# A change to a kernel

A Trainium2 kernel in raw Bass. Each change is traced through the code before it is run; then its result is given, and at the end why.

## The inputs

From the reference program:

~~~python
D_MODEL = 1024
BATCH = 1
SEQ = 1024
DEPTH = 2
DEC_BATCH = 8
DEC_SEQ = 16
PAST_LEN = 128
CHUNK = 64
N_A_LAYERS = DEPTH // 2
N_B_LAYERS = DEPTH - N_A_LAYERS
RET_HEADS = 4
RET_DK = D_MODEL // RET_HEADS
RET_DV = 2 * RET_DK
RET_QK_W = RET_HEADS * RET_DK
RET_VW = RET_HEADS * RET_DV
RET_IN = 2 * RET_QK_W + 2 * RET_VW
ROPE_BASE = 10000.0
FOX_HEADS = 8
FOX_KV_HEADS = 4
FOX_GROUP = FOX_HEADS // FOX_KV_HEADS
FOX_DH = 128
FOX_W = FOX_HEADS * FOX_DH
FOX_IN = 2 * FOX_W
KV_W = FOX_KV_HEADS * FOX_DH
KV_OUT = 2 * KV_W + FOX_HEADS
Q_BLOCK = 128
EPS = 1e-6
kernel_name = 'yoco_retention_fox_streaming_step'
F32 = jnp.float32
_drawn_inputs = setup_inputs
def setup_inputs(seed: int = 0) -> dict:
    key = jax.random.key(seed)
    ks = jax.random.split(key, 32)
    D = D_MODEL
    nrm = jax.random.normal
    s_d = D ** -0.5
    return {
        'x_prompt': nrm(ks[0], (BATCH, SEQ, D), F32),
        'x_sample': nrm(ks[1], (DEC_BATCH, DEC_SEQ, D), F32),
        'state_ret': 0.05 * nrm(ks[2], (N_A_LAYERS, DEC_BATCH, RET_HEADS, RET_DK, RET_DV), F32),
        'cache_k': nrm(ks[3], (DEC_BATCH, PAST_LEN, FOX_KV_HEADS, FOX_DH), F32),
        'cache_v': nrm(ks[4], (DEC_BATCH, PAST_LEN, FOX_KV_HEADS, FOX_DH), F32),
        'cache_logf': jax.nn.log_sigmoid(2.0 + nrm(ks[5], (DEC_BATCH, PAST_LEN, FOX_HEADS), F32)),
        'c_prompt': nrm(ks[6], (BATCH, D), F32),
        'c_sample': nrm(ks[7], (DEC_BATCH, D), F32),
        'a_norm_g': 1.0 + 0.02 * nrm(ks[8], (N_A_LAYERS, D), F32),
        'a_ada_w': 0.5 * s_d * nrm(ks[9], (N_A_LAYERS, D, 3 * D), F32),
        'a_ada_b': 0.02 * nrm(ks[10], (N_A_LAYERS, 3 * D), F32),
        'a_w_in': s_d * nrm(ks[11], (N_A_LAYERS, D, RET_IN), F32),
        'a_gn_g': 1.0 + 0.02 * nrm(ks[12], (N_A_LAYERS, RET_VW), F32),
        'a_w_out': (RET_VW ** -0.5) * nrm(ks[13], (N_A_LAYERS, RET_VW, D), F32),
        'kv_norm_g': 1.0 + 0.02 * nrm(ks[14], (D,), F32),
        'kv_ada_w': 0.5 * s_d * nrm(ks[15], (D, 2 * D), F32),
        'kv_ada_b': 0.02 * nrm(ks[16], (2 * D,), F32),
        'kv_w': s_d * nrm(ks[17], (D, KV_OUT), F32),
        'kv_fb': 2.0 + 0.1 * nrm(ks[18], (FOX_HEADS,), F32),
        'k_norm_g': 1.0 + 0.02 * nrm(ks[19], (FOX_DH,), F32),
        'b_norm_g': 1.0 + 0.02 * nrm(ks[20], (N_B_LAYERS, D), F32),
        'b_ada_w': 0.5 * s_d * nrm(ks[21], (N_B_LAYERS, D, 3 * D), F32),
        'b_ada_b': 0.02 * nrm(ks[22], (N_B_LAYERS, 3 * D), F32),
        'b_w_in': s_d * nrm(ks[23], (N_B_LAYERS, D, FOX_IN), F32),
        'b_q_norm_g': 1.0 + 0.02 * nrm(ks[24], (N_B_LAYERS, FOX_DH), F32),
        'b_w_out': (FOX_W ** -0.5) * nrm(ks[25], (N_B_LAYERS, FOX_W, D), F32),
    }
def setup_inputs(seed=0):
    import zlib
    import numpy as np
    out = dict(_drawn_inputs(seed))
    spreads = {}
    factors = {'cache_logf': 6.835,
     'a_gn_g': 8.0,
     'kv_norm_g': 2.98,
     'k_norm_g': 2.89,
     'b_norm_g': 8.0,
     'b_ada_b': 7.695,
     'b_q_norm_g': 8.0}
    for name, (base, spread) in spreads.items():
        noise = np.random.default_rng([zlib.crc32(name.encode()), seed]).standard_normal(out[name].shape)
        drawn = base * np.exp(spread * noise) if base else spread * noise
        out[name] = __import__('jax').numpy.asarray(drawn.astype(out[name].dtype))
    for name, factor in factors.items():
        out[name] = (out[name] * factor).astype(out[name].dtype)
    return out
~~~

## The kernel

This version passes the check below. Parts that the changes do not touch are left out, as marked.

~~~python
from contextlib import ExitStack, contextmanager
import numpy as np
import concourse.bass as bass
from concourse import mybir
F32 = mybir.dt.float32
F32R = mybir.dt.float32r
ALU = mybir.AluOpType
ACT = mybir.ActivationFunctionType
AX = mybir.AxisListType
P = 128
D = 1024
SEQ = 1024
# ... lines 13 to 15 left out
PT = SEQ // P
RH, DK, DV = 4, 256, 512
VW = RH * DV
FH, KVH, DH = 8, 4, 128
KT = D // P
CW = 512
# ... lines 22 to 25 left out
NEG = -1.0e30
ROPE_BASE = 10000.0
BR = 32
def tables():
# ... lines 30 to 58 left out
    mask = np.where(i[None, :] <= i[:, None], 0, NEG)
# ... lines 60 to 63 left out
    sel_group = np.zeros((FH, KVH, P))
    for kv in range(KVH):
        sel_group[2 * kv + row_g, kv, i] = 1
    mask_s, own_s = np.zeros((P, 2, P)), np.zeros((P, 2, P))
    for r in range(2):
        b = 4 * r + row_j
        ok = (i[None, :] // DEC_SEQ == b[:, None]) & (loc[None, :] <= row_q[:, None])
        mask_s[:, r] = np.where(ok, 0, NEG)
        own_s[:, r] = i[None, :] == (b * DEC_SEQ + row_q)[:, None]
    t = dict(ident=np.eye(P), cos=np.cos(ang), sin=np.sin(ang), intra=intra, intra_s=intra_s,
             qdec=qdec, qdec_s=qdec_s, kdec=kdec, kdec_s=kdec_s, cdec=cdec, cdec_s=cdec_s,
             sel_gate=sel_gate, sel_bias=sel_bias, mask=mask, sel_head=sel_head, sel_group=sel_group,
# ... lines 76 to 119 left out
def load_chunk(pr, sp, weight, chunk, first):
    with sp.Fori(first, SUBS // 2) as j:
# ... lines 122 to 127 left out
def columns(w, row0, c0):
    def pieces(raw, r):
        return [(raw[:, k], w[bass.ds(r + row0 + k * P, P), c0:c0 + CW]) for k in range(KS)]
# ... lines 131 to 136 left out
def split_hi(pr, act, chunk, slot, sub, gain=None):
# ... lines 138 to 141 left out
    for i in range(KS):
        k = sub * KS + i
        ins = act.activation(pr.w_hi[:, slot, k, :], pr.raw[:, sub % 2, i], ACT.Copy, scale=gain[:, k:k + 1])
# ... lines 145 to 156 left out
def modulation(pr, dve, m, t):
# ... lines 158 to 160 left out
    for jj in range(2):
        for c in range(4):
            ins = dve.tensor_scalar(pr.mod_a[m][:, 4 * jj + c, :], t[:, 2 + jj, c, 0:DEC_BATCH + 1], 1.0, pr.norm_g[:, m, 4 * jj + c:4 * jj + c + 1], ALU.add, ALU.mult)
    return ins
def condition(pr, x, x_rows, weight):
# ... lines 166 to 168 left out
    with ExitStack() as ctx:
        sb = lambda n, s, dt=F32: ctx.enter_context(nc.sbuf_tensor(n, s, dt))
        ps = lambda n, s: ctx.enter_context(nc.psum_tensor(n, s, F32))
# ... lines 172 to 175 left out
        bias = sb("ada_bias", [P, CW])
# ... lines 177 to 205 left out
        def _(pool):
            pool.memset(c_rows[:, :], 0.0).then_inc(c_ready, 1)
            pool.memset(bias[:, :], 0.0).then_inc(b_zero, 1)
            pool.wait_ge(b_zero, 1)
            for j in range(4):
                pool.dma_start(bias[BR * j:BR * j + 9, :], dr["a_ada_b"][0:1, j * CW:(j + 1) * CW].to_broadcast([9, CW])).then_inc(b_landed, 16)
# ... lines 212 to 216 left out
        def _(act):
# ... lines 218 to 221 left out
            for t in range(TILES):
# ... lines 223 to 226 left out
                act.activation(squares[:, t % 2], xv[:, t], ACT.Square, accum_out=stat[:, 0, t:t + 1]).then_inc(sq_done, 1)
# ... lines 228 to 247 left out
        def _(dve):
# ... lines 249 to 255 left out
            dve.tensor_tensor(rows[:, :], ps_ada[:, :], bias[:, :], ALU.add).then_inc(rows_ready, 1)
# ... lines 257 to 261 left out
            dve.tensor_scalar(stat[:, 1, :], stat[:, 0, :], 1.0 / D, EPS, ALU.mult, ALU.add).then_inc(me_done, 1)
            dve.wait_ge(rt_done, 1)
            dve.reciprocal(pr.rstd[:, :], stat[:, 2, :])
def project(pr, name, source, norm, mod, groups, chunk0, after, forget=False, gate_layer=None, residual=None, gain=None, sums=False, rows_here=None, side=False, after_gain=None):
    nc, dr = pr.nc, pr.dram
    with ExitStack() as ctx:
        sb = lambda n, s, dt=F32: ctx.enter_context(nc.sbuf_tensor(f"{name}_{n}", s, dt))
        ps = lambda n, s: ctx.enter_context(nc.psum_tensor(f"{name}_{n}", s, F32))
# ... lines 270 to 348 left out
        c0 = chunk0
        tile0 = 0
        used = [0, 0, 0, 0]
        for g in groups:
            g["c0"], g["tile0"], g["used"] = c0, tile0, list(used)
            g["tiles"] = 12 if g["kind"] == "rotary" else TILES
            g["per_slot"] = [3, 3, 3, 3] if g["kind"] == "rotary" else [3, 3, 3, 0]
            c0 += 2 * g["pairs"]
# ... lines 357 to 366 left out
        def pairs(eng, g, body):
# ... lines 368 to 372 left out
            if i1 > i0:
                with eng.Fori(i0, i1) as i:
# ... lines 375 to 381 left out
        def _(sp):
# ... lines 383 to 398 left out
            def side_load(c):
                for e in range(2):
                    k = 2 * (c % 4) + e
                    halves = [(dr["a_ada_w"], 4 * CW), (dr["b_ada_w"], 4 * CW)] if c < 4 else [(dr[("kv_ada_w", "b_ada_w")[c // 4 - 1]], h * 2 * CW) for h in range(2)]
                    for h, (w, c0) in enumerate(halves):
                        sp.dma_start(side_w[e][:, 2 * h:2 * h + 2], w[k * P:(k + 1) * P, c0:c0 + 2 * CW].rearrange("p (j c) -> p j c", j=2)).then_inc(side_landed[e], 16)
# ... lines 405 to 418 left out
        def _(pool):
# ... lines 420 to 429 left out
            for g in groups:
                def body(i, s, stop, head, g=g):
# ... lines 432 to 476 left out
        def _(act):
# ... lines 478 to 490 left out
            def squares(n):
# ... lines 492 to 494 left out
                act.activation(ht[:, 0, 0:CW], ost[:, n % 3, :], ACT.Square, accum_out=half_sums[:, n:n + 1]).then_inc(sq_done, 1)
            for g in groups:
                def body(i, s, stop, head, g=g):
                    c = g["c0"] + 2 * i + s
# ... lines 499 to 501 left out
                    if forget and s == 1:
                        act.wait_ge(z_ready, 1)
                        act.activation(f_abs[:, :], f_abs[:, :], ACT.Exp, scale=-1.0).then_inc(e_done, 1)
                        act.wait_ge(e_done, 1)
                        act.activation(f_abs[:, :], f_abs[:, :], ACT.Ln, bias=1.0).then_inc(e_done, 1)
# ... lines 507 to 510 left out
                    for t in range(g["tiles"]):
# ... lines 512 to 514 left out
                        if k in ("copy", "silu"):
                            act.wait_ge(stored[slot], 16 * (g["used"][slot] + 1 + seen[slot]) + (2 * i + s) * 16 * g["per_slot"][slot])
                            seen[slot] += 1
                            act.activation(ost[:, slot, :], ps_o[:, bank(g, t, head), :], ACT.Silu if k == "silu" else ACT.Copy).then_inc(evac, 1)
                        else:
# ... lines 520 to 523 left out
                            act.copy(stage[:, slot, 0:width], ps_o[:, bank(g, t, head), 0:width]).then_inc(evac, 1)
                        if sums:
                            squared = s * TILES + t if not head or t >= AHEAD else t - 2
# ... lines 527 to 529 left out
                        if head and t in early:
                            split_hi(pr, act, c + 1, 1 - s, early.index(t))
                        if k == "norm":
                            roots.append(g["post0"] + (2 * i + s) * TILES + t)
                            while len(roots) > (2 if head and t < g["tiles"] - 1 else 0):
                                act.wait_ge(root_in, roots.pop(0) + 1)
                                act.activation(small[:, 0, 2, :], small[:, 0, 1, :], ACT.Sqrt).then_inc(root_out, 1)
                        if not head and t % 2 and t < 2 * SUBS and not stop:
# ... lines 538 to 544 left out
        def _(pe):
# ... lines 546 to 619 left out
            for r, g in enumerate(groups):
                if side and r:
                    side_start(r)
                def body(i, s, stop, head, g=g, r=r):
                    c = g["c0"] + 2 * i + s
                    base = g["tile0"] + (2 * i + s) * g["tiles"]
                    pe.wait_ge(pr.raw_split, SUBS * c + SUBS + 2)
                    for t in range(AHEAD if head else 0, g["tiles"]):
                        pe.wait_ge(evac, base + t + (1 if g["kind"] == "rotary" else 2))
                        for k in range(KT):
                            products(g, s, t, k, head)
                        if side and t == g["tiles"] - 4:
                            if head:
# ... lines 633 to 640 left out
        def _(dve):
# ... lines 642 to 648 left out
            def modulated(d):
# ... lines 650 to 660 left out
                dve.tensor_scalar(z[:, 0:2 * NB3].rearrange("p (a c) -> p a c", a=2), src[:, 0:2, 0:NB3], A[:, d, DEC_BATCH:], B[:, d, DEC_BATCH:], ALU.mult, ALU.add)
                dve.tensor_scalar(z[:, 2 * NB3:SEQ], src[:, 2, 0:SEQ - 2 * NB3], A[:, d, DEC_BATCH:], B[:, d, DEC_BATCH:], ALU.mult, ALU.add)
                dve.wait_ge(dve_own, d + 1)
                dve.tensor_tensor(smp, smp, per[1], ALU.add).then_inc(ht_ready, 1)
# ... lines 665 to 684 left out
            def forget_gates():
# ... lines 686 to 688 left out
                fc.link(dve.tensor_scalar(f_sb[:, :], f_sb[:, :], f_bias[:, 0:1], None, ALU.add))
# ... lines 690 to 697 left out
            for g in groups:
# ... lines 699 to 701 left out
                def body(i, s, stop, head, g=g, k=k, per_chunk=per_chunk, start=start, nn=norm_no):
                    if g.get("plain") == s:
                        k, per_chunk = "copy", 0
                    c = g["c0"] + 2 * i + s
# ... lines 706 to 714 left out
                    for t in range(g["tiles"]):
                        slot = t % 3
                        if head and t in early:
                            split_lo(pr, dve, c + 1, 1 - s, early.index(t))
                        if k == "rotary" and t % 2:
# ... lines 720 to 732 left out
                            chain.link(dve.tensor_tensor(ost[:, t % 4, 0:NB3], a, b, ALU.add))
                            dve.sem_inc(posted, 1)
                        elif k == "norm":
# ... lines 736 to 740 left out
                            chain.link(dve.tensor_reduce(small[:, 0, 0, :], tmp[:, 0, :].rearrange("p (h c) -> p h c", h=4), AX.X, ALU.add))
                            n = g["post0"] + (2 * i + s) * TILES + t
                            dve.tensor_scalar(small[:, 0, 1, :], small[:, 0, 0, :], 1.0 / DH, EPS, ALU.mult, ALU.add).then_inc(root_in, 1)
# ... lines 744 to 750 left out
                            if g["scale"] != 1.0:
                                chain.link(dve.scalar_tensor_tensor(os, t4, g["scale"], gb, ALU.mult, ALU.mult))
# ... lines 753 to 755 left out
                        elif k == "residual":
# ... lines 757 to 765 left out
                            dve.tensor_tensor(ost[:, slot, :], tmp[:, t % 2, :], rin[:, t % 3], ALU.add).then_inc(posted, 1)
                        if not head and t % 2 and t < 2 * SUBS and not stop:
# ... lines 768 to 787 left out
            if sums:
                dve.wait_ge(sq_done, 2 * TILES)
                chain.link(dve.tensor_tensor(stat[:, 0, :], half_sums[:, 0:TILES], half_sums[:, TILES:2 * TILES], ALU.add))
                dve.tensor_scalar(stat[:, 1, :], stat[:, 0, :], 1.0 / D, EPS, ALU.mult, ALU.add).then_inc(me_done, 1)
                dve.wait_ge(rt_done, 1)
                dve.reciprocal(pr.rstd[:, :], stat[:, 2, :])
def middle(pr, x_rows, weights, after):
# ... lines 795 to 801 left out
    with ExitStack() as ctx:
        sb = lambda n, s, dt=F32: ctx.enter_context(nc.sbuf_tensor(f"mid_{n}", s, dt))
        ps = lambda n, s: ctx.enter_context(nc.psum_tensor(f"mid_{n}", s, F32))
# ... lines 805 to 953 left out
        def _(act):
# ... lines 955 to 962 left out
            def scaled_rows(i):
                t = i % T
                act.wait_ge(turned, i - 1)
                act.activation(rows[:, i % 2], x1[:, t], ACT.Copy, scale=stat[:, 2, t:t + 1]).then_inc(xs_ready, 1)
            high(0)
            high(1)
            for n in range(N):
# ... lines 970 to 977 left out
                if kinds[j] == "residual" and j >= 2:
                    act.wait_ge(added, n + 1)
                    act.activation(tmp[:, :], x1[:, t, (j % 2) * CW:(j % 2 + 1) * CW], ACT.Square, scale=D ** -0.5, accum_out=half_sums[:, j - 2, t:t + 1]).then_inc(squared, 1)
# ... lines 981 to 1008 left out
                if n == 5 * T + 1:
                    act.wait_ge(f_own, 6)
                    act.activation(f_abs[:, :], f_abs[:, :], ACT.Exp, scale=-1.0).then_inc(f_exp, 1)
                    act.wait_ge(f_exp, 1)
                    act.activation(f_abs[:, :], f_abs[:, :], ACT.Ln, bias=1.0).then_inc(f_exp, 1)
# ... lines 1014 to 1018 left out
        def _(pool):
            def shift(i):
# ... lines 1021 to 1023 left out
                if t < PT:
                    ins = pool.tensor_tensor(z[:, :, :], z[:, :, :], B[:, :, DEC_BATCH:].to_broadcast([P, KT, P]), ALU.add)
                else:
                    z4 = z[:, :, :].rearrange("p k (b q) -> p k b q", q=DEC_SEQ)
                    ins = pool.tensor_tensor(z4, z4, B[:, :, 0:DEC_BATCH].rearrange("p k (b o) -> p k b o", o=1).to_broadcast([P, KT, DEC_BATCH, DEC_SEQ]), ALU.add)
                ins.then_inc(shifted, 1)
            pool.memset(wf_parts[:, :].bitcast(F32), 0.0).then_inc(wf_clear, 1)
            for n in range(N):
                j, t = divmod(n, T)
                if kinds[j] == "residual":
# ... lines 1034 to 1037 left out
                    pool.tensor_tensor(x1[:, t, cols], x1[:, t, cols], tmp[:, :], ALU.add).then_inc(added, 1)
# ... lines 1039 to 1055 left out
        def _(dve):
# ... lines 1057 to 1061 left out
            def scale(i):
# ... lines 1063 to 1072 left out
            def forget_rows():
                dve.wait_ge(f_done, 1)
                for b in range(3):
                    rows_of = slice(b * BR, b * BR + FH)
                    dve.tensor_scalar(f_sb[rows_of, :], ps_t[rows_of, b // 2, b % 2, 0:NB3], f_bias[rows_of, 0:1], None, ALU.add).then_inc(f_own, 1)
# ... lines 1078 to 1091 left out
            for n in range(N):
# ... lines 1093 to 1103 left out
                if i is not None:
                    low(i) if i < 2 * T else scale(i)
                if t % 2 and t < 2 * SUBS:
                    split_lo(pr, dve, C0 + j + 1, 1 - j % 2, t // 2, gain=pr.gn_g[:, (j + 1) // 2] if j + 1 < RES else None)
                if j == 3:
                    dve.wait_ge(squared, T + t + 1)
                    dve.tensor_scalar(stat[:, 0, t:t + 1], half_sums[:, 1, t:t + 1], half_sums[:, 0, t:t + 1], EPS, ALU.add, ALU.add).then_inc(var, 1)
                    dve.wait_ge(root, t + 1)
                    dve.reciprocal(stat[:, 2, t:t + 1], stat[:, 1, t:t + 1]).then_inc(recip, 1)
                if kinds[j] == "norm":
# ... lines 1114 to 1117 left out
                    dve.tensor_reduce(small[:, m % 2, 0, :], tmp[:, :].rearrange("p (h c) -> p h c", h=4), AX.X, ALU.add).then_inc(sums, 1)
                    dve.wait_ge(sums, m + 1)
                    dve.tensor_scalar(small[:, m % 2, 1, :], small[:, m % 2, 0, :], 1.0 / DH, EPS, ALU.mult, ALU.add).then_inc(head_var, 1)
# ... lines 1121 to 1144 left out
def retention(pr):
    nc, dr = pr.nc, pr.dram
    NH2 = DK // P
    with ExitStack() as ctx:
        sb = lambda n, s, dt=F32: ctx.enter_context(nc.sbuf_tensor(f"ret_{n}", s, dt))
        ps = lambda n, s: ctx.enter_context(nc.psum_tensor(f"ret_{n}", s, F32))
# ... lines 1151 to 1170 left out
        ps_s = ps("ps_s", [P, 2, 512])
# ... lines 1172 to 1182 left out
        own, var, root, scaled, n_done, gated = sem("own"), sem("var"), sem("root"), sem("scaled"), sem("n_done"), sem("gated")
# ... lines 1184 to 1187 left out
        def _(sp):
# ... lines 1189 to 1219 left out
            with sp.Fori(1, RH) as h:
# ... lines 1221 to 1229 left out
        def _(pe):
# ... lines 1231 to 1233 left out
            with pe.Fori(0, RH) as h:
                def scores(c):
# ... lines 1236 to 1238 left out
                    for a in range(NH2):
                        pe.matmul(ps_s[:, c % 2, 0:P], kT[:, a, c * P:(c + 1) * P], qT[:, a, c * P:(c + 1) * P], start=a == 0, stop=a == NH2 - 1)
                    for a in range(NH2):
                        ins = pe.transpose(ps_s[:, c % 2, P + a * P:P + (a + 1) * P], kT[:, a, c * P:(c + 1) * P], pr.ident[:, :])
# ... lines 1243 to 1287 left out
        def _(pool):
# ... lines 1289 to 1292 left out
            with pool.Fori(0, RH) as h:
# ... lines 1294 to 1326 left out
        def _(act):
# ... lines 1328 to 1331 left out
            with act.Fori(0, RH) as h:
                for c in range(TILES):
                    act.wait_ge(var, h * TILES + c + 1)
                    act.activation(sc[:, c % 2, 1:2], sc[:, c % 2, 0:1], ACT.Sqrt).then_inc(root, 1)
                    act.wait_ge(own, h * 6 * TILES + 6 * c + 6)
                    act.wait_ge(gated, h * TILES + c) if c >= 2 else act.wait_ge(gated, h * TILES + 1)
                    act.activation(normed[:, c % 2, :], ps_o[:, c % 2, :], ACT.Identity, bias=sc[:, c % 2, 3:4], scale=sc[:, c % 2, 2:3]).then_inc(scaled, 1)
# ... lines 1339 to 1349 left out
        def stream_state(dve, h, m):
            par, j = m // 4, m % 4
            dve.wait_ge(upd, h * U + PT + m + 2)
            dve.scalar_tensor_tensor(r_in[:, par, j], r_in[:, par, j], cdec[:, 1, bass.ds(h, 1)], ps_u[:, (PT + m) % 2], ALU.mult, ALU.add).then_inc(state_new, 1)
        @block.vector
        def _(dve):
# ... lines 1356 to 1358 left out
            with dve.Fori(0, RH) as h:
                def decay(c):
# ... lines 1361 to 1367 left out
                    dve.tensor_tensor(s_in[:, c % 2, :], ps_s[:, c % 2, 0:P], intra[:, int(c == PT), bass.ds(h, 1), :].rearrange("p o i -> p (o i)"), ALU.mult)
                    if c < PT:
                        dve.tensor_scalar(k_tok[:, c % 2, :], ps_s[:, c % 2, P:3 * P], kdec[:, bass.ds(h, 1), 0:1].rearrange("p o i -> p (o i)"), None, ALU.mult).then_inc(decayed, 1)
                    else:
                        dve.tensor_copy(k_tok[:, c % 2, :], ps_s[:, c % 2, P:3 * P]).then_inc(decayed, 1)
                def new_state(c):
# ... lines 1374 to 1376 left out
                    else:
                        dve.wait_ge(state_new, h * U + c + 1)
                        dve.scalar_tensor_tensor(state[:, c % 2], state[:, (c - 1) % 2], cdec[:, 0, bass.ds(h, 1)], ps_u[:, c % 2], ALU.mult, ALU.add).then_inc(state_new, 1)
                def statistics(c):
# ... lines 1381 to 1384 left out
                    dve.bn_stats(st6[:, s, :], ps_o[:, s, :]).then_inc(own, 1)
                    dve.wait_ge(own, n + 1)
                    stand(dve, pr)
                    dve.bn_aggr(mv[:, s, :], st6[:, s, :]).then_inc(own, 1)
                    dve.wait_ge(own, n + 2)
                    dve.tensor_scalar(z[:, 0:1], mv[:, s, 1:2], EPS, None, ALU.add).then_inc(own, 1)
                    dve.wait_ge(own, n + 3)
                    dve.sem_inc(var, 1)
                    dve.wait_ge(root, h * TILES + c + 1)
                    dve.reciprocal(z[:, 2:3], z[:, 1:2]).then_inc(own, 1)
                    dve.wait_ge(own, n + 4)
                    dve.tensor_scalar(z[:, 3:4], mv[:, s, 0:1], z[:, 2:3], None, ALU.mult).then_inc(own, 1)
                    dve.wait_ge(own, n + 5)
                    dve.tensor_scalar(z[:, 3:4], z[:, 3:4], -1.0, None, ALU.mult).then_inc(own, 1)
# ... lines 1399 to 1425 left out
def attention(pr):
    nc, dr = pr.nc, pr.dram
    G = FH // KVH
    UNITS = G * PT + 2
    SCALE_L = (PT + 1) * P
    blocks = [u // G + 1 for u in range(G * PT)] + [2, 2]
    groups = [-(-b // 4) for b in blocks]
    first = [sum(groups[:u]) for u in range(UNITS + 1)]
    GROUPS = first[-1]
    with ExitStack() as ctx:
        sb = lambda n, s, dt=F32: ctx.enter_context(nc.sbuf_tensor(f"fox_{n}", s, dt))
        ps = lambda n, s: ctx.enter_context(nc.psum_tensor(f"fox_{n}", s, F32))
# ... lines 1438 to 1441 left out
        qT = work[:, 0:2 * SEQ].rearrange("p (a c) -> p a c", a=G)
        s_sb = work[:, 2 * SEQ:4 * SEQ].rearrange("p (a c) -> p a c", a=2)
# ... lines 1444 to 1451 left out
        sel_group = sb("sel_group", [FH, KVH, P])
        mask = sb("mask", [P, P])
        mask_s = sb("mask_s", [P, 2, P])
        own_s = sb("own_s", [P, 2, P])
        nf = sb("nf", [P, FH, SEQ])
        cum = nf[0:FH, 4, :]
        logf = nf[0:FH, 5:7, :].rearrange("p a c -> p (a c)")[:, 0:TOKENS]
        sel_head = nf[0:FH, 7, :].rearrange("p (a b) -> p a b", a=FH)
        nf_s = sb("nf_s", [P, KVH, 2, 2, P])
        fq = sb("fq", [P, PT, FH])
        fq_s = sb("fq_s", [P, KVH, 2])
        own_t = sb("own_t", [P, P])
        q = sb("q", [P, TILES, G * DH])
# ... lines 1465 to 1468 left out
        gt = sb("gt", [P, G * PT + 2, DH])
        ckT = sb("ckT", [P, DEC_BATCH * P])
        qTs = sb("qTs", [P, DEC_BATCH, G, DEC_SEQ])
        ost = sb("ost", [P, 2, DH])
        scaled = sb("scaled", [P, 2, DH])
        mx = sb("mx", [P, 3, 3])
        ps_s = ps("ps_s", [P, 2, 2, 512])
        ps_t = ps("ps_t", [P, 2, 512])
        ps_o = ps("ps_o", [P, 2, 512])
        f_landed, sel_landed, tabs, own, rec = sem("f_landed"), sem("sel_landed"), sem("tabs"), sem("own"), sem("rec")
# ... lines 1479 to 1483 left out
        s_done, s_read, negm, p_done = sem("s_done"), sem("s_read"), sem("negm"), sem("p_done")
# ... lines 1485 to 1487 left out
        X = -(-(TILES + DEC_BATCH + G * TILES) // 4)
        items = ([("k", t) for t in range(PT)] + [("q", t * G + h) for h in range(G) for t in range(PT)]
                 + [("k", PT)] + [("q", PT * G + h) for h in range(G)] + [None] + [("c", b) for b in range(DEC_BATCH)])
        X0 = X - DEC_BATCH // 4
        SELF = 5
        block = ctx.enter_context(nc.Block())
        def stream_rows(n, r, name, heads=range(G)):
            for j in range(4):
                for h in heads:
                    p0, b = BR * j + DEC_SEQ * h, 4 * r + j
                    yield slice(p0, p0 + DEC_SEQ), dr[name][SEQ + b * DEC_SEQ:SEQ + (b + 1) * DEC_SEQ, bass.ds(n * G * DH + h * DH, DH)]
        def store_streams(eng, n, heads=range(G)):
            for r in range(2):
                u = G * PT + r
                eng.wait_ge(fin, n * UNITS + u + 2)
                for rows, dst in stream_rows(n, r, "o2", heads):
                    eng.dma_start(dst, ost[rows, u % 2, :]).then_inc(streams_out[u % 2], 16)
        @block.sync
        def _(sp):
            sp.dma_start(logf[:, :], dr["logf"]).then_inc(f_landed, 16)
            sp.dma_start(sel_head[:, :, :].rearrange("p a b -> p (a b)"), pr.table["sel_head"]).then_inc(sel_landed, 16)
            with nc.allow_non_contiguous_dma(reason="eight columns"):
                sp.dma_start(c_tok[:, :, :], dr["cache_logf"].rearrange("b p h -> p b h")).then_inc(tabs, 16)
            for dst, name in ((sel_group, "sel_group"), (mask, "mask"), (mask_s, "mask_s"), (own_s, "own_s")):
                flat = dst[:] if len(dst.shape) == 2 else dst[:].rearrange("p a b -> p (a b)")
                sp.dma_start(flat, pr.table[name]).then_inc(tabs, 16)
            def load_qk(n):
                kvc = bass.ds(n * DH, DH)
                sp.dma_start(k[:, 0:PT], dr["k_prompt"][:, kvc].rearrange("(t p) c -> p t c", p=P)).then_inc(qk_in, 16)
                sp.dma_start(k[:, PT], dr["k_sample"][:, kvc]).then_inc(qk_in, 16)
                sp.dma_start(ck[:, :, :], dr["cache_k"][:, :, kvc].rearrange("b p c -> p b c")).then_inc(qk_in, 16)
                sp.dma_start(q[:, :, :], dr["q"][:, bass.ds(n * G * DH, G * DH)].rearrange("(t p) c -> p t c", p=P)).then_inc(qk_in, 16)
            def load_values(n):
                kvc = bass.ds(n * DH, DH)
                sp.dma_start(v[:, 0:PT], dr["v_prompt"][:, kvc].rearrange("(t p) c -> p t c", p=P)).then_inc(v_in, 16)
                sp.dma_start(v[:, PT], dr["v_sample"][:, kvc]).then_inc(v_in, 16)
                sp.dma_start(cv[:, :, :], dr["cache_v"][:, :, kvc].rearrange("b p c -> p b c")).then_inc(v_in, 16)
                sp.dma_start(gt[:, 0:G * PT].rearrange("p (t g) c -> p t (g c)", g=G), dr["g2"][0:SEQ, bass.ds(n * G * DH, G * DH)].rearrange("(t p) c -> p t c", p=P)).then_inc(g_in, 16)
            def load_stream_gates(n):
                for r in range(2):
                    for rows, src in stream_rows(n, r, "g2"):
                        sp.dma_start(gt[rows, G * PT + r], src).then_inc(gs_in, 16)
            for s in range(2):
                sp.sem_inc(streams_out[s], 128)
# ... lines 1532 to 1538 stand in the diff
                load_values(n + 1)
                store_streams(sp, n)
                load_stream_gates(n + 1)
            store_streams(sp, KVH - 1, range(1))
            for s in range(2):
                sp.wait_ge(streams_out[s], 128 + KVH * 128)
        @block.tensor
        def _(pe):
            pe.wait_ge(f_landed, 16)
            for t in range(TILES):
                ins = pe.transpose(ps_t[:, 0, t * FH:(t + 1) * FH], logf[:, t * P:(t + 1) * P], pr.ident[0:FH, 0:FH])
            ins.then_inc(lf_turned, 1)
            pe.wait_ge(cum_ready, 1)
            for t in range(PT):
                ins = pe.transpose(ps_t[:, 1, t * FH:(t + 1) * FH], cum[:, t * P:(t + 1) * P], pr.ident[0:FH, 0:FH])
            ins.then_inc(fq_turned, 1)
            pe.wait_ge(tabs, 5 * 16)
            for b in range(DEC_BATCH):
                ins = pe.transpose(ps_s[0:FH, 1, b // 4, (b % 4) * P:(b % 4 + 1) * P], c_tok[:, b, :], pr.ident[:, :])
            ins.then_inc(c_turned, 1)
            pe.wait_ge(cum_split, 3)
            for h in range(FH):
                pe.wait_ge(nf_read, h + 1)
                if h == 1:
                    pe.wait_ge(c_read, 1)
                for a in range(2):
                    for m, part in enumerate((cum_hi, cum_lo)):
                        ins = pe.matmul(ps_s[:, h % 2, a, :], sel_r[:, h, :], part[:, a * 512:(a + 1) * 512], start=m == 0, stop=m == 1)
                ins.then_inc(nf_done, 1)
            pe.wait_ge(sums_ready, 1)
            for n in range(KVH):
                for r in range(2):
                    m = 2 * n + r
                    pe.wait_ge(nfs_read, m + 1)
                    pe.matmul(ps_o[:, m % 2, P:2 * P], sel_group[:, n, :], cum_n[:, :], start=True, stop=True, skip_group_check=True)
                    for j in range(4):
                        b = 4 * r + j
                        ins = pe.matmul(ps_o[BR * j:BR * (j + 1), m % 2, 0:P], sel_group[:, n, BR * j:BR * (j + 1)], cum_c[:, b * PAST:(b + 1) * PAST],
# ... lines 1577 to 1583 stand in the diff
                    for y, item in enumerate(items[4 * x:4 * x + 4]):
                        if item:
                            what, z = item
                            src = k[:, z, :] if what == "k" else ck[:, z, :] if what == "c" else q[:, z // G, (z % G) * DH:(z % G + 1) * DH]
                            ins = pe.transpose(ps_t[:, x % 2, y * P:(y + 1) * P], src, pr.ident[:, :])
                    ins.then_inc(x_turned, 1)
                for x in range(X0):
                    turn_inputs(x)
                pe.wait_ge(x_ready, n * X + X0 + 2)
                def scores(u):
                    pe.wait_ge(s_read, n * UNITS + u + 1)
                    t, h = u // G, u % G
                    if u < G * PT:
                        L = (t + 1) * P
                        for a in range(-(-L // 512)):
                            w = min(512, L - 512 * a)
                            ins = pe.matmul(ps_s[:, u % 2, a, 0:w], qT[:, h, t * P:(t + 1) * P], kT[:, a * 512:a * 512 + w], start=True, stop=True)
                    else:
                        r = u - G * PT
                        rows = qTs[:, :, :, :].rearrange("p b g q -> p (b g q)")
                        pe.matmul(ps_s[:, u % 2, 0, P:2 * P], rows[:, r * P:(r + 1) * P], kT[:, SEQ:SEQ + P], start=True, stop=True, skip_group_check=True)
                        for j in range(4):
                            b = 4 * r + j
                            ins = pe.matmul(ps_s[BR * j:BR * (j + 1), u % 2, 0, 0:P], rows[:, b * BR:(b + 1) * BR], ckT[:, b * P:(b + 1) * P],
                                            start=True, stop=True, tile_position=(0, BR * j), skip_group_check=True)
                    ins.then_inc(s_done, 1)
                def turn(u, x):
                    m = first[u] + x
                    pe.wait_ge(pt_ready, n * GROUPS + m + 1)
                    for y in range(min(4, blocks[u] - 4 * x)):
                        b = 4 * x + y
                        ins = pe.transpose(ps_t[:, m % 2, y * P:(y + 1) * P], s_sb[:, u % 2, b * P:(b + 1) * P], pr.ident[:, :])
                    ins.then_inc(t_done, 1)
                def values(u, x):
                    m = first[u] + x
                    pe.wait_ge(pt_ready, n * GROUPS + m + 3)
                    o = ps_o[:, u % 2, 0:DH]
                    if u < G * PT:
                        for y in range(min(4, blocks[u] - 4 * x)):
                            b = 4 * x + y
                            ins = pe.matmul(o, pT[:, m % 2, y * P:(y + 1) * P], v[:, b, :], start=b == 0, stop=b == blocks[u] - 1)
                    else:
                        r = u - G * PT
                        pe.matmul(o, pT[:, m % 2, P:2 * P], v[:, PT, :], start=True, stop=False, skip_group_check=True)
                        for j in range(4):
                            ins = pe.matmul(ps_o[BR * j:BR * (j + 1), u % 2, 0:DH], pT[:, m % 2, BR * j:BR * (j + 1)], cv[:, 4 * r + j, :],
                                            start=False, stop=True, tile_position=(0, BR * j), skip_group_check=True)
                    ins.then_inc(pv_done, 1)
                scores(0)
                scores(1)
                pe.wait_ge(nfs_read, 2 + 2 * KVH)
                for x in range(X0, X):
                    turn_inputs(x)
                pe.wait_ge(x_ready, n * X + X + 2)
                pe.wait_ge(v_in, n * 48 + 48)
                for u in range(UNITS):
                    pe.wait_ge(p_done, n * UNITS + u + 1)
                    for x in range(groups[u]):
                        turn(u, x)
                    if u + 2 < UNITS:
                        scores(u + 2)
                    pe.wait_ge(scales_used, n * UNITS + u + 1)
                    for x in range(groups[u]):
                        values(u, x)
        @block.scalar
        def _(act):
            act.sem_inc(nf_read, 2)
            act.sem_inc(scales_used, 2)
            act.sem_inc(x_ready, 2)
            act.sem_inc(x_turned, 1)
            act.sem_inc(pt_ready, 2)
            act.wait_ge(sel_landed, 16)
            act.copy(sel_r[:, :, :], sel_head[:, :, :]).then_inc(cum_split, 1)
            act.wait_ge(cum_ready, 1)
            act.copy(cum_hi[:, :], cum[:, :]).then_inc(cum_split, 1)
            for h in range(FH):
                act.wait_ge(nf_done, h + 1)
                if h == 4:
                    act.wait_ge(sums_ready, 1)
# ... lines 1663 to 1669 stand in the diff
                    if x < X0 - 1:
                        what, z = items[4 * x]
                        dst = kT[:, z * P:(z + 4) * P] if what == "k" else qT[:, z % G, (z // G) * P:(z // G + 4) * P]
                        ins = act.copy(dst, src)
                    elif x < X0:
                        act.copy(kT[:, SEQ:SEQ + P], src[:, 0:P])
                        for h in range(G):
                            ins = act.copy(qTs[:, :, h, :], src[:, (1 + h) * P:(2 + h) * P].rearrange("p (b q) -> p b q", q=DEC_SEQ))
                    else:
                        b = items[4 * x][1]
                        ins = act.copy(ckT[:, b * P:(b + 4) * P], src)
                    ins.then_inc(x_ready, 1)
# ... lines 1682 to 1688 stand in the diff
                    act.wait_ge(fin, n * UNITS + max(u, 1))
                    act.activation(scaled[:, u % 2, :], ps_o[:, u % 2, 0:DH], ACT.Copy, scale=mx[:, u % 3, 2:3]).then_inc(scales_used, 1)
                exp(0)
                for u in range(UNITS):
                    for x in range(groups[u]):
                        m = first[u] + x
                        act.wait_ge(t_done, n * GROUPS + m + 1)
                        if m >= 2:
                            act.wait_ge(pv_done, n * GROUPS + m - 1)
                        w = min(4, blocks[u] - 4 * x) * P
                        act.copy(pT[:, m % 2, 0:w], ps_t[:, m % 2, 0:w]).then_inc(pt_ready, 1)
                    if u + 1 < UNITS:
                        exp(u + 1)
                    if u:
                        scale(u - 1)
            store_streams(act, KVH - 1, range(1, G))
        @block.gpsimd
        def _(pool):
            credit(pool, pr, stored)
            pool.sem_inc(fin, 1)
            pool.wait_ge(lf_out, 1)
# ... lines 1710 to 1716 stand in the diff
                    if u == 0:
                        pool.wait_ge(g_in, n * 16 + 16)
                    if u == G * PT:
                        pool.wait_ge(gs_in, n * 256 + 256)
                    pool.wait_ge(stored[s], n * PT * 16 + 16 + 16 * (u // 2))
                    if u < 2:
                        pool.wait_ge(streams_out[s], n * 128 + 128)
                    pool.tensor_tensor(ost[:, s, :], scaled[:, s, :], gt[:, u, :], ALU.mult).then_inc(fin, 1)
                    if u < G * PT:
                        pool.wait_ge(fin, n * UNITS + u + 2)
                        t, h = u // G, u % G
                        pool.dma_start(dr["o2"][t * P:(t + 1) * P, bass.ds(n * G * DH + h * DH, DH)], ost[:, s, :]).then_inc(stored[s], 16)
            pool.wait_ge(lf_stored, 32)
            for s in range(2):
                pool.wait_ge(stored[s], 16 + KVH * PT * 16)
        @block.vector
        def _(dve):
            chain = Chain(dve, own)
            dve.sem_inc(rec, 3)
            dve.sem_inc(s_read, 2)
            dve.sem_inc(nfs_read, 2)
            chain.link(dve.memset(ones[:, :], 1.0))
            dve.wait_ge(f_landed, 16)
            chain.link(dve.tensor_tensor_scan(cum[:, :], ones[:, :], logf[:, 0:SEQ], 0.0, ALU.mult, ALU.add))
            dve.sem_inc(cum_ready, 1)
            dve.wait_ge(lf_turned, 1)
            dve.tensor_copy(logf_tok[:, :, :], ps_t[:, 0, 0:TILES * FH].rearrange("p (t h) -> p t h", t=TILES)).then_inc(lf_out, 1)
            dve.wait_ge(cum_split, 2)
            dve.tensor_tensor(cum_lo[:, :], cum[:, :], cum_hi[:, :].bitcast(F32), ALU.subtract).then_inc(cum_split, 1)
            dve.wait_ge(c_turned, 1)
            chain.link(dve.tensor_copy(c_logf[:, :].rearrange("p (a c) -> p a c", a=2), ps_s[0:FH, 1]))
            dve.sem_inc(c_read, 1)
            def stream_sums(b):
                c = slice(b * PAST, (b + 1) * PAST)
                chain.link(dve.tensor_tensor_scan(cum_c[:, c], ones[:, 0:PAST], c_logf[:, c], 0.0, ALU.mult, ALU.add))
                w = slice(b * DEC_SEQ, (b + 1) * DEC_SEQ)
                chain.link(dve.tensor_tensor_scan(cum_n[:, w], ones[:, 0:DEC_SEQ], logf[:, SEQ + b * DEC_SEQ:SEQ + (b + 1) * DEC_SEQ],
                                                  cum_c[:, (b + 1) * PAST - 1:(b + 1) * PAST], ALU.mult, ALU.add))
            for b in range(2):
                stream_sums(b)
            dve.wait_ge(fq_turned, 1)
            chain.link(dve.tensor_copy(fq[:, :, :], ps_t[:, 1, 0:PT * FH].rearrange("p (t h) -> p t h", t=PT)))
            for b in range(2, DEC_BATCH):
                stream_sums(b)
            dve.sem_inc(sums_ready, 1)
            dve.sem_inc(prep, 1)
            for n in range(KVH):
                for r in range(2):
                    m = 2 * n + r
                    dve.wait_ge(nfs_done, m + 1)
                    f_new = ps_o[:, m % 2, P:2 * P]
                    chain.link(dve.tensor_tensor(own_t[:, :], f_new, own_s[:, r, :], ALU.mult))
                    chain.link(dve.tensor_reduce(fq_s[:, n, r:r + 1], own_t[:, :], AX.X, ALU.add))
                    chain.link(dve.tensor_scalar(nf_s[:, n, r, 0, :], ps_o[:, m % 2, 0:P], -1.0, None, ALU.mult))
                    chain.link(dve.scalar_tensor_tensor(nf_s[:, n, r, 1, :], f_new, -1.0, mask_s[:, r, :], ALU.mult, ALU.add))
                    dve.sem_inc(nfs_read, 1)
# ... lines 1773 to 1779 stand in the diff
                        dve.wait_ge(t_done, n * GROUPS + first[u - 1])
                    own0 = start + n * UNITS * 2 + u * 2
                    s, L = u % 2, blocks[u] * P
# ... lines 1783 to 1792 stand in the diff
                                                 nf_s[:, bass.ds(n, 1), r].rearrange("p o a c -> p (o a c)"), ALU.add, ALU.add).then_inc(own, 2)
                    dve.wait_ge(own, own0 + 2)
                    dve.sem_inc(s_read, 1)
                    dve.wait_ge(rec, n * UNITS + u + 1)
                    dve.tensor_reduce(mx[:, u % 3, 0:1], s_sb[:, s, 0:L], AX.X, ALU.max, negate=True).then_inc(negm, 1)
                def over_sum(u):
                    dve.wait_ge(p_done, n * UNITS + u + 1)
                    dve.wait_ge(scales_used, n * UNITS + max(u, 1))
                    dve.reciprocal(mx[:, u % 3, 2:3], mx[:, u % 3, 1:2]).then_inc(rec, 1)
                softmax(0)
                softmax(1)
                for u in range(UNITS):
                    if u + 2 < UNITS:
                        softmax(u + 2)
                    over_sum(u)
                u = UNITS - 1
                dve.wait_ge(scales_used, n * UNITS + u + 2)
                dve.wait_ge(pv_done, n * GROUPS + GROUPS)
                dve.wait_ge(rec, n * UNITS + UNITS + 3)
                dve.wait_ge(fin, n * UNITS + u)
                dve.tensor_scalar(scaled[:, u % 2, :], ps_o[:, u % 2, 0:DH], mx[:, u % 3, 2:3], None, ALU.mult).then_inc(scales_used, 1)
def build(nc, dram, table):
    with ExitStack() as ctx:
        pr = Program(nc, ctx, dram, table)
        dr = dram
        def tile_rows(name, t):
            return dr[name][t * P:(t + 1) * P, :]
        def columns_of(name, c0):
            return lambda c, w: dr[name][:, c0 + c:c0 + c + w].rearrange("(t p) c -> p t c", p=P)
        def x_rows(t):
            return dr["x_prompt"][t * P:(t + 1) * P, :] if t < PT else dr["x_sample"]
        def to_rows(name, c0=0):
            return lambda c, t: dr[name][t * P:(t + 1) * P, bass.ds(c * CW + c0, CW)]
        def split_rows(prompt, sample):
            return lambda c, t: dr[prompt][t * P:(t + 1) * P, :] if t < PT else dr[sample]
        def turned_rows(c, m):
            part, n, half = m // 6, m % 6 // 2, m % 2
            return dr["qkT"][bass.ds(c * 4 + part * 2 + half, 1), :, n * NB3:(n + 1) * NB3].rearrange("o p t -> p (o t)")
        qk = [head_columns(dr["a_w_in"], h) for h in range(RH)]
        wv = [columns(dr["a_w_in"], 0, 2 * D + CW * c) for c in range(4)]
# ... lines 1833 to 1853 left out
_SHAPES = {
    "x_prompt": (SEQ, D), "x_sample": (P, D), "state_ret": (DEC_BATCH, RH, DK, DV),
    "cache_k": (DEC_BATCH, PAST, KVH * DH), "cache_v": (DEC_BATCH, PAST, KVH * DH), "cache_logf": (DEC_BATCH, PAST, FH),
    "c_prompt": (1, D), "c_sample": (DEC_BATCH, D),
    "a_norm_g": (1, D), "a_ada_w": (D, 3 * D), "a_ada_b": (1, 3 * D), "a_w_in": (D, 6 * D), "a_gn_g": (1, VW), "a_w_out": (VW, D),
    "kv_norm_g": (1, D), "kv_ada_w": (D, 2 * D), "kv_ada_b": (1, 2 * D), "kv_w": (D, 2 * KVH * DH + FH), "kv_fb": (FH, 1), "k_norm_g": (1, DH),
    "b_norm_g": (1, D), "b_ada_w": (D, 3 * D), "b_ada_b": (1, 3 * D), "b_w_in": (D, 2 * D), "b_q_norm_g": (1, DH), "b_w_out": (D, D),
}
_OUTS = {
    "y_prompt": (SEQ, D), "y_sample": (P, D), "state_prompt": (RH, DK, DV), "k_prompt": (SEQ, KVH * DH), "v_prompt": (SEQ, KVH * DH),
    "logf_prompt": (SEQ, FH), "state_sample": (DEC_BATCH, RH, DK, DV), "k_sample": (P, KVH * DH), "v_sample": (P, KVH * DH), "logf_sample": (P, FH),
}
_FINAL = {
    "y_prompt": (1, SEQ, D), "y_sample": (DEC_BATCH, DEC_SEQ, D), "state_prompt": (1, 1, RH, DK, DV), "k_prompt": (1, SEQ, KVH, DH),
    "v_prompt": (1, SEQ, KVH, DH), "logf_prompt": (1, SEQ, FH), "state_sample": (1, DEC_BATCH, RH, DK, DV),
    "k_sample": (DEC_BATCH, DEC_SEQ, KVH, DH), "v_sample": (DEC_BATCH, DEC_SEQ, KVH, DH), "logf_sample": (DEC_BATCH, DEC_SEQ, FH),
# ... lines 1870 to 1893 left out
~~~

## The check

Each version is built for the chip and then run in the instruction-level simulator with its race detector on. The run must end, and the outputs must be finite and agree with the reference within bounds. A version can fail by a data race, a semaphore race, a deadlock, NaN or inf, wrong values, a read of memory that it has not written, or a refusal by the build. The simulator fills memory that was never written with NaN and refuses most reads of bytes that still belong to an earlier tile.

## Change 1, to the kernel above

~~~diff
--- before.py
+++ after.py
@@ -1532,7 +1532,7 @@
             load_qk(0)
             load_values(0)
             load_stream_gates(0)
-            with sp.Fori(0, KVH - 1) as n:
+            for n in range(KVH - 1):
                 sp.wait_ge(x_turned, n * X + X + 1)
                 load_qk(n + 1)
                 sp.wait_ge(fin, n * UNITS + UNITS + 1)
@@ -1577,7 +1577,7 @@
                                         start=True, stop=True, tile_position=(0, BR * j), skip_group_check=True)
                     ins.then_inc(nfs_done, 1)
             pe.wait_ge(nf_read, 2 + FH)
-            with pe.Fori(0, KVH) as n:
+            for n in range(KVH):
                 pe.wait_ge(qk_in, n * 64 + 64)
                 def turn_inputs(x):
                     pe.wait_ge(x_ready, n * X + x + 1)
@@ -1663,7 +1663,7 @@
                 act.mul(nf[:, h, :].rearrange("p (a c) -> p a c", a=2), ps_s[:, h % 2], -1.0).then_inc(nf_read, 1)
             act.wait_ge(nf_read, 2 + FH)
             act.sem_inc(prep, 1)
-            with act.Fori(0, KVH) as n:
+            for n in range(KVH):
                 for x in range(X):
                     act.wait_ge(x_turned, n * X + x + 2)
                     src = ps_t[:, x % 2, :]
@@ -1682,7 +1682,7 @@
                 def exp(u):
                     act.wait_ge(negm, n * UNITS + u + 1)
                     w = s_sb[:, u % 2, 0:blocks[u] * P]
-                    act.activation(w, w, ACT.Exp, bias=mx[:, u % 3, 0:1], accum_out=mx[:, u % 3, 1:2]).then_inc(p_done, 1)
+                    act.activation(w, w, ACT.Exp, bias=mx[:, u % 3, 0:1], scale=-1.0 if u < G * PT else 1.0, accum_out=mx[:, u % 3, 1:2]).then_inc(p_done, 1)
                 def scale(u):
                     act.wait_ge(pv_done, n * GROUPS + first[u + 1])
                     act.wait_ge(rec, n * UNITS + u + 4)
@@ -1710,7 +1710,7 @@
             with nc.allow_non_contiguous_dma(reason="rows of eight"):
                 pool.dma_start(dr["logf_prompt"].rearrange("(t p) h -> p t h", p=P), logf_tok[:, 0:PT, :]).then_inc(lf_stored, 16)
                 pool.dma_start(dr["logf_sample"], logf_tok[:, PT, :]).then_inc(lf_stored, 16)
-            with pool.Fori(0, KVH) as n:
+            for n in range(KVH):
                 for u in range(UNITS):
                     s = u % 2
                     pool.wait_ge(scales_used, n * UNITS + u + 3)
@@ -1773,7 +1773,7 @@
             dve.sem_inc(prep, 1)
             start = chain.n
             dve.wait_ge(prep, 3)
-            with dve.Fori(0, KVH) as n:
+            for n in range(KVH):
                 def softmax(u):
                     dve.wait_ge(s_done, n * UNITS + u + 1)
                     if u >= 2:
@@ -1783,10 +1783,21 @@
                     if u < G * PT:
                         t, h = u // G, u % G
                         head = bass.ds(n * G + h, 1)
-                        sv, pv = s_sb[:, s, 0:L], ps_s[:, s].rearrange("p a c -> p (a c)")[:, 0:L]
-                        dve.scalar_tensor_tensor(sv, pv, fq[:, t, head], nf[:, head, 0:L].rearrange("p o c -> p (o c)"), ALU.add, ALU.add).then_inc(own, 1)
-                        dve.wait_ge(own, own0 + 1)
-                        dve.tensor_tensor(s_sb[:, s, L - P:L], s_sb[:, s, L - P:L], mask[:, :], ALU.add).then_inc(own, 1)
+                        pv = ps_s[:, s].rearrange("p a c -> p (a c)")
+                        row = lambda c0, c1: nf[:, head, c0:c1].rearrange("p o c -> p (o c)")
+                        own_block = s_sb[:, s, L - P:L]
+                        dve.tensor_tensor(own_block, pv[:, L - P:L], row(L - P, L), ALU.add).then_inc(own, 1)
+                        dve.wait_ge(rec, n * UNITS + u + 1)
+                        so_far = -NEG
+                        if t:
+                            dve.tensor_tensor_reduce(s_sb[:, s, 0:L - P], pv[:, 0:L - P], row(0, L - P), -1.0, so_far, ALU.add, ALU.min, mx[:, u % 3, 0:1]).then_inc(own, 1)
+                            so_far = mx[:, u % 3, 0:1]
+                        else:
+                            dve.sem_inc(own, 1)
+                        dve.wait_ge(own, own0 + 2)
+                        dve.sem_inc(s_read, 1)
+                        dve.tensor_tensor_reduce(own_block, own_block, mask[:, :], -1.0, so_far, ALU.add, ALU.min, mx[:, u % 3, 0:1]).then_inc(negm, 1)
+                        return
                     else:
                         r = u - G * PT
                         dve.scalar_tensor_tensor(s_sb[:, s, 0:L], ps_s[:, s, 0, 0:L], fq_s[:, bass.ds(n, 1), r:r + 1].rearrange("p o c -> p (o c)"),
~~~

### Trace

1. Hunks in order.
 - SP, PE, ACT, Pool and DVE: the five attention `Fori` loops become Python `for n in range(...)`. Wait values and `bass.ds` offsets become integers.
 - ACT `exp(u)`: gains `scale=-1.0` for `u < 16` and 1.0 for the two stream units. It touches `s_sb`, `mx` and `p_done`.
 - DVE `softmax(u)`, prompt branch: drops `fq` and the separate max. It adds one `tensor_tensor` and one or two `tensor_tensor_reduce`. It touches `ps_s`, `nf`, `s_sb`, `mask`, `mx`, `own`, `rec`, `s_read` and `negm`, and returns early.

2. Constants: G = 2, PT = 8, UNITS = 18, KVH = 4. `blocks` is 1,1,2,2,...,8,8,2,2. `s_sb` and `ps_s` have two slots (`u % 2`), `mx` has three (`u % 3`).

3. Do the unrolled loops change any count? Every wait was already linear in n and no semaphore is reset inside the printed loops. SP runs n = 0..2, issuing `load_qk(1..3)`, with `load_qk(0)` in front; PE waits `qk_in` for 64, 128, 192, 256. `gs_in` gains 256 per n (16 row sets of 16), and Pool waits 256, 512, 768, 1024. These equal the register values of the loop form. Integer `bass.ds` already occurs in `load_qk(0)` and `store_streams(sp, KVH - 1, range(1))`. The nested functions are redefined in each n and called only within it, so no closure sees a later n. This closes.

4. Does the arithmetic still give the softmax? With the argument order (scale, starting value, op0, op1, accumulator), the first reduce writes x = -(score + nf) over columns 0 to L-P and takes the minimum into `mx[...,0]`. The own block is first score + nf without a sign, then becomes -(score + nf + mask). A masked entry is +1e30. The minimum of x is minus the maximum score, which is the value that the old `negate=True` max left. ACT computes exp(-1·x + min x) = exp(score - max), and a masked entry gives exp(-1e30 + ...) = 0. The diagonal is always allowed by `i[None, :] <= i[:, None]`, so the minimum comes from an unmasked entry.

5. Is the dropped `fq[:, t, head]` needed? It was one value per partition, added to every column of that query row. A constant per row cancels between score and max, and therefore in the normalised output. The old sum also passed through values of the size of `fq` or `nf`, so fp32 rounding is of the same order. The stream units keep `fq_s`, positive scores, the old max and scale 1.0. The test `u < G * PT` in `exp` selects the same units as the branch in `softmax`.

6. First trip, u = 0, n = 0: t = 0, L = 128. The `tensor_tensor` reads `pv[:, 0:128]` and writes `s_sb[:, 0, 0:128]`, own +1. `rec` starts at 3 and the wait asks for 1. `so_far` is 1e30; `dve.sem_inc(own, 1)` adds the other count. The wait is for `own0 + 2`. Could the sequencer's increment satisfy it while the `tensor_tensor` is in flight? The PSUM page warns that a sequencer increment is not a completion signal. Here both units are needed: from a base of `own0` the sequencer alone gives `own0 + 1`. The base is settled because every earlier unit waited for its own full two. The wait therefore still needs the engine-attached increment.

7. Middle trip, u = 7: t = 3, L = 512, slot 1. The `tensor_tensor` writes columns 384 to 512 and the first reduce writes 0 to 384. The two are disjoint in `s_sb`, so the removed wait for `own0 + 1` protects nothing now. Both are counted before `dve.wait_ge(own, own0 + 2)`. The last reduce then reads the own block and `mx[:, 1, 0:1]`, both after that wait, so the same-engine stale read that the Trainium skill (VectorE: DVE Perf Modes) describes for a scalar operand has a wait in front of it.

8. Last prompt trip, u = 15: t = 7, L = 1024. The first reduce covers 896 columns of `ps_s[:, 1]`, across both banks; `scores` writes both, a = 0 and a = 1, before `s_done`. The old instruction read all 1024 in the same way. The unit's `own` total is two, as `own0 = start + n * UNITS * 2 + u * 2` expects; a stream unit adds 2 at once.

9. Is `s_read` signalled too early? The last reduce reads no PSUM: its inputs are `own_block`, `mask` and `mx`. Both PSUM readers are done at `own0 + 2`, so PE may overwrite that slot in `scores(u + 2)`.

10. Can the `rec` wait, now ahead of `s_read`, block? For softmax(v), v ≥ 3, the over_sums through v-3 have been issued, giving 3 + 18n + (v - 2) = 18n + v + 1, exactly the wait. Those reciprocals precede it on DVE with their own waits already passed, so they complete. For n = 1, u = 0 the wait is 19, while 3 + 18 = 21 is reached. No cycle.

11. Is the early write of `mx[...,0]` safe against `exp(u - 3)`, which reads it as bias? over_sum(u - 3) waits `p_done` for that exp, and `rec` is waited before the first reduce. At t = 0 the only writer is the last reduce, also after it. `scale` reads column 2, which is not written here.

12. Is `s_sb[s]` free at the first `tensor_tensor`? For u ≥ 2, `t_done` at `first[u - 1]` covers all transposes of unit u-2, which follow its exp. For u < 2 of a later n, `s_done` comes from a PE matmul after the previous n's transposes in the queue, and the TensorE page states that matmuls complete in program order. The ACT evacuations concern `ps_t`, not `s_sb`.

13. Does `exp` see complete data? `negm` is attached to the last reduce, issued only after `own0 + 2`. Both column ranges and the minimum are therefore ready. The early `return` skips the shared tail, so `s_read` and `negm` rise once per unit, not twice.

14. Operand legality: each new instruction has at most one PSUM tensor (`pv`), with `nf` or `mask` in SBUF, all fp32. The last reduce has two SBUF tensors and a pointer scalar, all starting at partition 0, so the different-quadrant hazard is absent. Output and in0 are the same bytes elementwise. The starting value is a `[P, 1]` operand that is also the accumulator output. The Trainium skill does not say whether this instruction takes a pointer there, nor whether the scale applies before the reduction; the code is consistent only if both hold.

15. Weighing: no count, ordering or sign breaks in the printed lines. The riskiest access is the last reduce reading `mx[:, u % 3, 0:1]` as its start and writing it back. Its ordering is closed by `dve.wait_ge(own, own0 + 2)` and, against ACT, by the `rec` wait. What remains is a possible refusal of that operand. The forecast is a pass.

Verdict before the run: it passes the check (chance of passing: 80 in 100).

### Result

The version passed the check. It also gave the right result on a Trainium2 chip.

## Why change 1 passed

A near version produced NaN or inf:

~~~text
NonfiniteError: dt.float32@fox_work_set+2048:[[6656, 128], [1, 128]]_acted has 7531 nonfinite elements, 45.965576171875%
~~~

From that version to this one (the hunks that bear on the fault; 5 others are left out):

~~~diff
--- before.py
+++ after.py
@@ -1683,5 +1683,5 @@
                     act.wait_ge(negm, n * UNITS + u + 1)
                     w = s_sb[:, u % 2, 0:blocks[u] * P]
-                    act.activation(w, w, ACT.Exp, bias=mx[:, u % 3, 0:1], accum_out=mx[:, u % 3, 1:2]).then_inc(p_done, 1)
+                    act.activation(w, w, ACT.Exp, bias=mx[:, u % 3, 0:1], scale=-1.0 if u < G * PT else 1.0, accum_out=mx[:, u % 3, 1:2]).then_inc(p_done, 1)
                 def scale(u):
                     act.wait_ge(pv_done, n * GROUPS + first[u + 1])
@@ -1789,7 +1789,7 @@
                         dve.tensor_tensor(own_block, pv[:, L - P:L], row(L - P, L), ALU.add).then_inc(own, 1)
                         dve.wait_ge(rec, n * UNITS + u + 1)
-                        so_far = NEG
+                        so_far = -NEG
                         if t:
-                            dve.tensor_tensor_reduce(s_sb[:, s, 0:L - P], pv[:, 0:L - P], row(0, L - P), 1.0, so_far, ALU.add, ALU.max, mx[:, u % 3, 0:1]).then_inc(own, 1)
+                            dve.tensor_tensor_reduce(s_sb[:, s, 0:L - P], pv[:, 0:L - P], row(0, L - P), -1.0, so_far, ALU.add, ALU.min, mx[:, u % 3, 0:1]).then_inc(own, 1)
                             so_far = mx[:, u % 3, 0:1]
                         else:
@@ -1797,5 +1797,5 @@
                         dve.wait_ge(own, own0 + 2)
                         dve.sem_inc(s_read, 1)
-                        dve.tensor_tensor_reduce(own_block, own_block, mask[:, :], 1.0, so_far, ALU.add, ALU.max, mx[:, u % 3, 0:1]).then_inc(negm, 1)
+                        dve.tensor_tensor_reduce(own_block, own_block, mask[:, :], -1.0, so_far, ALU.add, ALU.min, mx[:, u % 3, 0:1]).then_inc(negm, 1)
                         return
                     else:
~~~

The likeliest place to break was the sign of the row statistic handed to ACT. `exp` adds `mx[:, u % 3, 0:1]` as bias, so that column must hold minus the row's largest score. The `tensor_tensor_reduce` calls pass no `negate=True`, as the replaced `tensor_reduce` did; their scale of -1.0 stores negated scores, and `ALU.min` from `-NEG` gives minus the maximum. `scale=-1.0 if u < G * PT else 1.0` turns the scores back, so ACT computes exp(score - max), at most 1. The stream units keep positive scores and scale 1.0.

The near version had 1.0, `NEG`, `ALU.max` and no scale, so the bias was +max and ACT computed exp(score + max). Its message names a 128-column block of the `work` buffer at +2048, which is `2 * SEQ`: slot 0 of `s_sb`, and with one block that is unit 0. 7531 of 16384 values is 45.97 %, below the 8256 unmasked entries of a causal 128 by 128 block. Masked entries near -1e30 still give 0; entries whose score + max is large overflow to inf.

The deciding rule, `out = func(scale * in + bias)`, comes from the Trainium skill's ScalarE page; that the reduce applies its scale before the minimum is consistent with the passing run.

The trace in hindsight. The forecast was right. Step 4 decided it: "minus the maximum score" is what the bias needs, with the ACT scale matching. One clause of step 4 is inexact: the new minimum is not "the value that the old `negate=True` max left", since the old scores also held `fq`; step 5 shows that this per-row constant cancels. Recounted: the `rec` total before `softmax(v)`, v ≥ 3, is 3 + 18n + (v - 2) = 18n + v + 1, as step 10 has it; 16 stream row sets of 16 give 256 per n, as in step 3.

Step 14 left two doubts: a `[P, 1]` start value that is also the accumulator output, and scaling before the reduction. The simulator pass shows that the build takes both and the values agree; the correct result on the chip settles them there. Step 6 takes the base `start = chain.n` from `Chain`, whose code is left out.

To carry over. When a fused multiply-and-reduce replaces a max with `negate=True`, check that stored scores, reduction, start value and the scale of the later `ACT.Exp` share one sign, so that the exponent is score minus max in each branch.
